# A change to a kernel

A Trainium2 kernel in raw Bass. Each change is traced through the code before it is run; then its result is given, and at the end why.

## The inputs

From the reference program:

~~~python
D_MODEL = 1024
BATCH = 1
SEQ = 1024
DEPTH = 2
GRID_W = 64
CTX_LEN = 256
N_EVEN = (DEPTH + 1) // 2
N_ODD = DEPTH // 2
RET_HEADS = 4
RET_DK = 128
RET_DV = 128
RET_CHUNK = 128
CONV_CH = D_MODEL // 2
CONV_WIDTH = 31
MLA_HEADS = 8
MLA_Q_LORA = D_MODEL // 2
MLA_KV_LORA = D_MODEL // 4
MLA_NOPE = 128
MLA_ROPE = 64
MLA_V = 128
MLA_QK = MLA_NOPE + MLA_ROPE
ATTN_BLOCK = 128
N_EXPERTS = 16
EC_CAPACITY_FACTOR = 2
EXPERT_FF = 1024
ROPE_BASE = 10000.0
EPS = 1e-6
A_QK = RET_HEADS * RET_DK
A_V = RET_HEADS * RET_DV
EVEN_SPLIT = (A_QK, 2 * A_QK, 2 * A_QK + A_V, 2 * A_QK + 2 * A_V, 2 * A_QK + 3 * A_V, 2 * A_QK + 3 * A_V + CONV_CH)
EVEN_IN = 2 * A_QK + 3 * A_V + 2 * CONV_CH
EVEN_MIX = A_V + CONV_CH
ODD_SPLIT = (MLA_Q_LORA, MLA_Q_LORA + MLA_KV_LORA)
ODD_IN = MLA_Q_LORA + MLA_KV_LORA + MLA_ROPE
ODD_MIX = MLA_HEADS * MLA_V
kernel_name = "hybrid_retention_conv_mla_ecmoe_dit"
~~~

The reference program's inputs, by name, type and shape:

~~~text
x: float32 [1, 1024, 1024]
c: float32 [1, 1024]
ctx: float32 [1, 256, 1024]
c_ctx: float32 [1024]
mod_w: float32 [2, 1024, 6144]
mod_b: float32 [2, 6144]
norm1_g: float32 [2, 1024]
norm2_g: float32 [2, 1024]
ev_w_in: float32 [1, 1024, 3584]
ret_decay_f: float32 [1, 4]
ret_decay_b: float32 [1, 4]
ret_gn_g: float32 [1, 512]
conv_w: float32 [1, 31, 512]
conv_b: float32 [1, 512]
conv_ln_g: float32 [1, 512]
conv_ln_b: float32 [1, 512]
ev_w_out: float32 [1, 1024, 1024]
od_w_in: float32 [1, 1024, 832]
mla_q_a_g: float32 [1, 512]
mla_kv_a_g: float32 [1, 256]
mla_w_uq: float32 [1, 512, 1536]
mla_w_ukv: float32 [1, 256, 2048]
mla_qk_g_q: float32 [1, 192]
mla_qk_g_k: float32 [1, 192]
od_w_out: float32 [1, 1024, 1024]
router_w: float32 [2, 1024, 16]
moe_w_gate: float32 [2, 16, 1024, 1024]
moe_w_up: float32 [2, 16, 1024, 1024]
moe_w_down: float32 [2, 16, 1024, 1024]
~~~

## The kernel

This version passes the check below. Parts that the changes do not touch are left out, as marked.

~~~python
from contextlib import ExitStack
import concourse.bass as bass
from concourse import mybir
F32 = mybir.dt.float32
F32R = mybir.dt.float32r
U32 = mybir.dt.uint32
ALU = mybir.AluOpType
ACT = mybir.ActivationFunctionType
AX = mybir.AxisListType
P = 128
D = 1024
KD = D // P
SEQ = 1024
CTX = 256
XT = SEQ // P
# ... lines 16 to 19 left out
BANK = 512
# ... lines 21 to 38 left out
ROPE = 64
QKD = NOPE + ROPE
QL = 512
KVL = 256
KEYT = NT
NE = 16
# ... lines 45 to 50 left out
PIECES = 6
HALVES = 2 * PIECES
# ... lines 53 to 56 left out
class Signals:
    def __init__(self, nc, stage):
        self.nc, self.stage, self.held = nc, stage, []
    def __call__(self, name):
        s = self.nc.alloc_semaphore(self.stage + "_" + name)
# ... lines 62 to 74 left out
        self.ring, self.at = ring, at
# ... lines 76 to 148 left out
        self.at = {(kind, n): i for i, (n, kind, _) in enumerate(self.pieces)}
# ... lines 150 to 164 left out
def front(nc, io, g, conv):
    with ExitStack() as st:
        tile = tiles_of(nc, st, "fr")
        sem = Signals(nc, "fr")
        f = Front()
        at = nc.sbuf_base
# ... lines 171 to 177 left out
        raw = [tile(f"raw{b}", [P, 4 * BANK]) for b in range(2)]
# ... lines 179 to 193 left out
        raw_in, x_in, cs_in = sem.pair("raw_in"), sem.pair("x_in"), sem.pair("cs_in")
# ... lines 195 to 202 left out
        hi_set, lo_set, half_free = sem("hi_set"), sem("lo_set"), sem("half_free")
# ... lines 204 to 221 left out
        with nc.Block() as block:
            @block.sync
            def _(sp):
# ... lines 225 to 236 left out
                def load_raw(i):
                    n, kind, _ = f.pieces[i]
                    if i >= 2:
                        last, last_kind, _ = f.pieces[i - 2]
                        if last_kind == "w":
                            sp.wait_ge(lo_set, last + 1)
# ... lines 243 to 248 left out
                    sp.dma_start(raw[i % 2][:, :], src).then_inc(raw_in[i % 2], 16)
# ... lines 250 to 325 left out
            def _(pe):
# ... lines 327 to 337 left out
                def products(s, b):
# ... lines 339 to 345 left out
                    elif t == 0:
                        pe.wait_ge(lo_set, m + 1)
# ... lines 348 to 359 left out
                    for i, (k, n) in enumerate(order):
                        if s == 0 and i == 8:
                            pe.wait_ge(lo_set, m + 1)
# ... lines 363 to 400 left out
                for s in range(f.STEPS):
# ... lines 402 to 406 left out
                    if 0 <= j < f.MODS:
                        i = f.at["mod", j]
                        pe.wait_ge(raw_in[i % 2], f.arrived("mod", j)[1])
# ... lines 410 to 413 left out
            def _(act):
# ... lines 415 to 421 left out
                def high_w(m):
                    b, n = f.arrived("w", m)
                    act.wait_ge(raw_in[b], n)
                    if m >= 3:
                        c, half = divmod(m - 3, 2)
                        if half:
                            act.wait_ge(prod, NT * (c + 1))
                        else:
                            act.wait_ge(half_free, c + 1)
                    nc.scalar.copy(whi[m % 3][:, :, :], slot(b)).then_inc(hi_set, 1)
                def high_h(t):
                    act.wait_ge(h_turned, t + 2)
                    nc.scalar.copy(hh[t][:, :, :], g.psum[:, 0:2, :].rearrange("p a (k n) -> p (a k) n", n=P)).then_inc(hh_set, 1)
                def evacuate(s):
# ... lines 436 to 453 left out
                    if c == 3:
                        nc.scalar.activation(dst, src, ACT.Copy, scale=HD ** -0.5).then_inc(evac, 1)
                    elif c < 5:
                        nc.scalar.copy(dst, src).then_inc(evac, 1)
                    else:
                        nc.scalar.activation(dst, src, ACT.Silu).then_inc(evac, 1)
                def copy_turned(s):
# ... lines 461 to 466 left out
                    else:
                        if s - 2 in QK:
                            act.wait_ge(turned_out[s % 2], stored(QK, s - 2))
                        nc.scalar.copy(turned_to[s % 2], g.psum[:, 5 + s % 2, :]).then_inc(turn_copied, 1)
# ... lines 471 to 474 left out
                nc.scalar.copy(gain, g.psum[:, 0:2, :].rearrange("p a n -> p (a n)")).then_inc(gain_set, 1)
                square(0)
                for n in range(2):
                    act.wait_ge(spread, 3 + 2 * n)
                    nc.scalar.copy(brow[0][:, n * BANK:(n + 1) * BANK], g.psum[:, 4 + n, :]).then_inc(b_set, 1)
# ... lines 480 to 498 left out
            def _(dve):
# ... lines 500 to 512 left out
                def first_low(n):
                    dve.wait_ge(hh_set, n + 1)
                    nc.vector.tensor_tensor(hl[0][:, 4 * n:4 * n + 4, :], g.psum[:, n, :].rearrange("p (k n) -> p k n", n=P),
                                            hh[0][:, 4 * n:4 * n + 4, :].bitcast(F32), ALU.subtract).then_inc(hl_set, 1)
# ... lines 517 to 519 left out
                def scale(t):
                    b, m = t % 2, int(t >= XT)
                    dve.wait_ge(rstd_set, 2 * t + 2)
                    if t == XT:
                        dve.wait_ge(a_made, 3)
                    if t == 1:
                        dve.wait_ge(spread, 1)
                    else:
                        dve.wait_ge(h_turned, t)
                    nc.vector.scalar_tensor_tensor(h[b], x[b], rstd[b][:, 0:1], arow[m], ALU.mult, ALU.mult).then_inc(scaled, 1)
                    dve.wait_ge(scaled, t + 2)
                    nc.vector.tensor_tensor(h[b], h[b], brow[m], ALU.add).then_inc(h_set, 1)
                def low_h(t):
                    dve.wait_ge(hh_set, t + 2)
                    nc.vector.tensor_tensor(hl[t][:, :, :], g.psum[:, 0:2, :].rearrange("p a (k n) -> p (a k) n", n=P),
                                            hh[t][:, :, :].bitcast(F32), ALU.subtract).then_inc(hl_set, 1)
                def low_w(m):
                    b, _ = f.arrived("w", m)
                    dve.wait_ge(hi_set, m + 1)
                    nc.vector.tensor_tensor(wlo[m % 3][:, :, :], slot(b), whi[m % 3][:, :, :].bitcast(F32),
                                            ALU.subtract).then_inc(lo_set, 1)
# ... lines 541 to 627 left out
def retention(nc, io, g, conv):
    with ExitStack() as st:
        tile = tiles_of(nc, st, "re")
        sem = Signals(nc, "re")
# ... lines 632 to 670 left out
        def hs(x, h, at=0):
            return x[:, at + h * HD:at + (h + 1) * HD]
        with nc.Block() as block:
# ... lines 674 to 774 left out
            def _(dve):
# ... lines 776 to 784 left out
                nc.vector.tensor_tensor(lg[:, :], lg[:, :], lga[:, :], ALU.subtract).then_inc(setup, 1)
# ... lines 786 to 913 left out
            def _(act):
# ... lines 915 to 928 left out
                nc.scalar.activation(decay[:, :], lg[:, :], ACT.Exp, scale=float(P)).then_inc(tables_made, 1)
                act.wait_ge(ln_in, 16)
                def cut(i):
# ... lines 932 to 934 left out
                    nc.scalar.copy(ys[:, :].rearrange("p (j n) -> p j n", j=4), conv.y[:, :, c0:c0 + P]).then_inc(c_cut, 1)
# ... lines 936 to 947 left out
                for i in range(NT):
# ... lines 949 to 953 left out
                    nc.scalar.activation(yn[:, :], g.psum[:, 6, :], ACT.Identity, bias=cnm[:, 0:1],
                                         scale=crs[:, 0:1]).then_inc(c_normed, 1)
# ... lines 956 to 968 left out
def mixer_out(nc, io, g, layer):
# ... lines 970 to 974 left out
    with ExitStack() as st:
        tile = tiles_of(nc, st, f"mo{layer}")
        sem = Signals(nc, f"mo{layer}")
# ... lines 978 to 997 left out
        wh_set, wl_set = sem("wh_set"), sem("wl_set")
# ... lines 999 to 1027 left out
        with nc.Block(no_gpsimd_drain=True) as block:
# ... lines 1029 to 1086 left out
            def _(pe):
# ... lines 1088 to 1097 left out
                def output(a, c, ks):
                    for k in ks:
                        if a.t == 0 and c == 0 and k % 2 == 0:
                            pe.wait_ge(wl_set, k // 2 + 1)
# ... lines 1102 to 1180 left out
                pe.wait_ge(wh_set, 1)
# ... lines 1182 to 1186 left out
            def _(dve):
                dve.sem_inc(split, 2)
                def low_w(n, c):
                    dve.wait_ge(wh_set, n + 1)
                    if even and n < 2:
                        for k in range(2 * n, 2 * n + 2):
                            last = nc.vector.scalar_tensor_tensor(wl[:, k, :], g.ring[:, k * D:(k + 1) * D], gn[:, k:k + 1],
                                                                  wh[:, k, :].bitcast(F32), ALU.mult, ALU.subtract)
                    else:
                        last = nc.vector.tensor_tensor(w_low[:, c], g.ring[:, c], w_high[:, c].bitcast(F32), ALU.subtract)
                    last.then_inc(wl_set, 1)
                def low(a):
                    dve.wait_ge(high_set, a.t + 1)
                    nc.vector.tensor_tensor(mix_low[a.b][:, :], mix[a.b], mix_high[a.b][:, :].bitcast(F32),
                                            ALU.subtract).then_inc(split, 1)
# ... lines 1202 to 1310 left out
            def _(act):
# ... lines 1312 to 1314 left out
                def high_w(n, c):
                    if even and n < 2:
                        for k in range(2 * n, 2 * n + 2):
                            last = nc.scalar.activation(wh[:, k, :], g.ring[:, k * D:(k + 1) * D], ACT.Copy,
                                                        scale=gn[:, k:k + 1])
                    else:
                        last = nc.scalar.copy(w_high[:, c], g.ring[:, c])
                    last.then_inc(wh_set, 1)
                def copy_r(a):
                    act.wait_ge(r_turned, a.t + 2)
                    act.wait_ge(split, a.t + 1)
                    nc.scalar.copy(mix[a.b][:, 0:HALF], g.psum[:, 0, :]).then_inc(mix_set, 1)
                def high(a):
# ... lines 1328 to 1331 left out
                    nc.scalar.copy(mix_high[a.b][:, :], mix[a.b]).then_inc(high_set, 1)
                turned_bank = g.psum[:, 5:7, :].rearrange("p a n -> p (a n)")
                def copy_b(s):
# ... lines 1335 to 1337 left out
                    nc.scalar.copy(aT, turned_bank).then_inc(bT_set, 1)
                def copy_a(p, n=None):
# ... lines 1340 to 1345 left out
                    nc.scalar.copy(aT[:, c], turned_bank[:, c]).then_inc(aT_set, 1)
                def copy_aff(q):
# ... lines 1348 to 1351 left out
                    nc.scalar.copy(g.affT[r, c0:c0 + P], g.psum[0:NE, 7, P:2 * P]).then_inc(affT_set, 1)
# ... lines 1353 to 1405 left out
def load_half(sp, io, g, expert, m):
# ... lines 1407 to 1409 left out
    sp.dma_start(g.ring[:, c0:c0 + w], rows(io["moe_w"], expert * PIECES + i)[:, b * w:(b + 1) * w]
                 ).then_inc(g.half_in[m], 16)
def load_later(sp, io, g, part):
    w = KD * (QL + KVL + ROPE)
    if part == 0:
        for j in range(4):
            c = slice(j * w // 4, (j + 1) * w // 4)
            sp.dma_start(g.ring[:, c], io["od_w_in"][:, c]).then_inc(g.later_in[j], 16)
        sp.dma_start(g.ring[:, w:w + D], io["norm1_g"][1].partition_broadcast(P)).then_inc(g.later_rows_in, 16)
    else:
        for m, which in enumerate((SC1, SH1)):
# ... lines 1421 to 1426 stand in the diff
        nr = self.nr = 32 * (3 - layer) - NE
        self.val, self.idx = tile("val", [nr, CAPX]), tile("idx", [nr, CAPX], U32)
# ... lines 1429 to 1437 left out
    def weights(self, sp):
        for m in range(HALVES):
            load_half(sp, self.io, self.g, self.layer * NE, m)
    def sort(self, dve):
        nc, g, ctx, val, idx, rank, both = self.nc, self.g, self.ctx, self.val, self.idx, self.rank, self.both
# ... lines 1443 to 1471 left out
        nc.vector.scalar_tensor_tensor(step[:, :], ia, float(-half), ib, ALU.add, ALU.subtract).then_inc(chosen, 1)
# ... lines 1473 to 1486 left out
    def turn(self, pe):
        nc, g = self.nc, self.g
        pe.wait_ge(self.rank_set, 6 if self.ctx else 4)
# ... lines 1490 to 1506 left out
def experts(nc, io, g, layer):
    ctx = layer == 0
    acc = io["x1_d"] if layer == 0 else io["out"]
    base = 16 * NE * layer
    with ExitStack() as st:
        tile = tiles_of(nc, st, f"ex{layer}")
        sem = Signals(nc, f"ex{layer}")
        whi = [tile(f"whi{n}", [P, 4, BANK], F32R) for n in range(RING)]
        wlo = [tile(f"wlo{n}", [P, 4, BANK], F32R) for n in range(RING)]
        carve = Carve(g.ring, PIECES * PIECE)
# ... lines 1517 to 1522 left out
        hi_set, lo_set, half = sem("hi_set"), sem("lo_set"), sem("half")
# ... lines 1524 to 1526 left out
        if ctx:
            xc, xcT = g.xc, tile("xcT", [P, KD, CAPC])
            silc, hc = tile("silc", [P, 2, P]), tile("hc", [P, 2, P])
# ... lines 1530 to 1535 stand in the diff
            return g.ring[:, i * PIECE:(i + 1) * PIECE].rearrange("p (k n) -> p k n", k=KD)
        def known(e):
            return isinstance(e, int)
        with nc.Block(no_gpsimd_drain=True) as block:
            @block.sync
            def _(sp):
                sp.dma_start(grow[:, :], mod_row(io["mod_d"], 0, layer, G2)).then_inc(row_in, 16)
                if ctx:
# ... lines 1544 to 1547 left out
                with sp.Fori(0, NE - 1) as e:
                    for m in range(HALVES):
                        sp.wait_ge(lo_set, HALVES * e + (m + 1))
                        if ctx:
                            settle(sp, g)
                            sp.wait_ge(c_read, 3 * e + (ORDER[m][0] // 2 + 1))
                        load_half(sp, io, g, e + (layer * NE + 1), m)
                if layer == 0:
                    sp.wait_ge(lo_set, HALVES * (NE - 1) + TAKEN[1])
                    settle(sp, g)
                    sp.wait_ge(c_read, 3 * (NE - 1) + 1)
                    settle(sp, g)
                    load_later(sp, io, g, 0)
                    sp.wait_ge(lo_set, HALVES * (NE - 1) + TAKEN[3])
                    settle(sp, g)
                    sp.wait_ge(c_read, 3 * (NE - 1) + 2)
# ... lines 1564 to 1566 left out
            def _(pool):
# ... lines 1568 to 1570 left out
                def add(dst, idx, e, src, done):
                    pool.indirect_dma_start(dst, bass.IndirectOffsetOnAxis(ap=idx[:, e:e + 1], axis=0), src[:, :], None,
                                            compute_op=ALU.add).then_inc(done, 16)
                def tokens(e):
                    pool.wait_ge(x_turned, e)
                    gather(xs, g.idx_x, e, g.xs_in)
# ... lines 1577 to 1594 stand in the diff
            @block.tensor
            def _(pe):
                def turn_x(e):
                    pe.wait_ge(g.xs_in, 16 * (e + 1) + base)
                    last = transpose_tile(nc, g, 4, xs)
                    if ctx:
                        pe.wait_ge(g.xc_in, 16 * (e + 1))
                        if not (known(e) and e < 2):
                            pe.wait_ge(yc_set, e - 1)
# ... lines 1604 to 1621 left out
                def context_up(e, j):
# ... lines 1623 to 1632 left out
                    last.then_inc(c_read, 1)
                def context_down(e):
# ... lines 1635 to 1641 left out
                    last.then_inc(c_read, 1)
                def products(e, m):
                    i, b = ORDER[m]
                    pe.wait_ge(lo_set, HALVES * e + m + 1)
# ... lines 1646 to 1658 left out
                    for k in range(4):
                        for first, (x, w) in enumerate(((hi, whi), (hi, wlo), (lo, whi))):
# ... lines 1661 to 1663 left out
                    last.then_inc(half, 1)
                def step(e, final=False):
                    for m in range(HALVES):
# ... lines 1667 to 1673 stand in the diff
                        if m == 7 and not final:
                            turn_x(e + 1)
                        if m == 8:
                            turn_h(e, 1)
                        if ctx and m == 9:
                            turn_c(e, final)
# ... lines 1680 to 1685 left out
                step(NE - 1, final=True)
            @block.scalar
            def _(act):
                def high(e, m):
                    i, b = ORDER[m % HALVES]
                    act.wait_ge(g.half_in[m % HALVES], 16 * (e + m // HALVES + 1) + base)
                    if m >= RING or not (known(e) and e == 0):
                        act.wait_ge(half, HALVES * e + m - RING + 1)
                    nc.scalar.copy(whi[m % RING][:, :, :], slot(i)[:, 4 * b:4 * b + 4, :]).then_inc(hi_set, 1)
                def silu(e, i):
                    act.wait_ge(half, HALVES * e + 2 * i + 2)
# ... lines 1697 to 1704 left out
                def copy_xc(e):
                    act.wait_ge(x_turned, e + 1)
                    nc.scalar.copy(xcT[:, :, :], g.psum[:, 7, 256:512].rearrange("p (k n) -> p k n", k=KD)).then_inc(xc_set, 1)
# ... lines 1708 to 1711 left out
                def silu_c(e):
                    act.wait_ge(c_read, 3 * e + 2)
# ... lines 1714 to 1717 left out
                def copy_hc(e):
                    act.wait_ge(c_turned, e + 1)
                    nc.scalar.copy(hcT[:, :, :], g.psum[:, 7, 256:512].rearrange("p (k n) -> p k n", k=2)).then_inc(c_hT, 1)
                def step(e, final=False):
# ... lines 1722 to 1734 left out
                    if ctx:
                        if not final:
                            copy_xc(e + 1)
                        copy_hc(e)
                    if not final:
                        for m in range(HALVES, HALVES + RING):
                            high(e, m)
                for m in range(RING):
                    high(0, m)
                high_x(0)
                if ctx:
                    copy_xc(0)
                step(0)
# ... lines 1748 to 1753 stand in the diff
                    i, b = ORDER[m % HALVES]
                    dve.wait_ge(hi_set, HALVES * e + m + 1)
                    n = m % RING
                    nc.vector.tensor_tensor(wlo[n][:, :, :], slot(i)[:, 4 * b:4 * b + 4, :], whi[n][:, :, :].bitcast(F32),
                                            ALU.subtract).then_inc(lo_set, 1)
# ... lines 1759 to 1764 left out
                def low_x(e):
                    for b in range(2):
                        dve.wait_ge(xh_set, 2 * e + b + 1)
                        c = slice(4 * b, 4 * b + 4)
                        nc.vector.tensor_tensor(xl[:, c, :], g.psum[:, 4 + b, :].rearrange("p (k n) -> p k n", k=4),
                                                xh[:, c, :].bitcast(F32), ALU.subtract).then_inc(x_set, 1)
                def low_h(e, q):
                    dve.wait_ge(hh_set, 2 * e + q + 1)
                    c = slice(4 * q, 4 * q + 4)
                    nc.vector.tensor_tensor(hl[:, c, :], g.psum[:, q, :].rearrange("p (k n) -> p k n", k=4),
                                            hh[:, c, :].bitcast(F32), ALU.subtract).then_inc(hl_set, 1)
# ... lines 1776 to 1781 left out
                def out(e, n):
                    dve.wait_ge(half, HALVES * e + 11 + n)
# ... lines 1784 to 1788 left out
                def out_c(e):
                    dve.wait_ge(c_read, 3 * e + 3)
                    if not (known(e) and e == 0):
                        dve.wait_ge(c_out, 16 * e)
                    nc.vector.scalar_tensor_tensor(yc[:, :], g.psum[:, 7, 0:256], g.gate_c[:, bass.ds(e, 1)], growc[:, :],
                                                   ALU.mult, ALU.mult).then_inc(yc_set, 1)
                def step(e, final=False):
                    for i in range(3):
                        low(e, 4 + 2 * i)
                        gated(e, i)
                        low(e, 5 + 2 * i)
                    low_h(e, 0)
                    low(e, 10)
                    gated(e, 3)
                    low(e, 11)
                    if ctx:
                        gated_c(e)
                    if not final:
                        low_x(e + 1)
                    low_h(e, 1)
                    if not final:
                        low(e, 12)
                        low(e, 13)
# ... lines 1812 to 1820 stand in the diff
                    low(0, m)
                low_x(0)
                for m in range(2, RING):
                    low(0, m)
                dve.wait_ge(row_in, 80 if ctx else 16)
                step(0)
# ... lines 1827 to 1832 stand in the diff
    OF_HEAD = XT + NT
    ORDER = [0, 1, 8, 2, 9, 3, 4, 5, 6, 7]
    AHEAD = 3
# ... lines 1836 to 1838 left out
    def __init__(self):
# ... lines 1840 to 1846 left out
        at = {step[:1] + step[2:]: s for s, step in enumerate(self.steps) if step[1] == 0}
# ... lines 1848 to 1856 left out
        for i in range(AH * XT // 2):
            a, at = 2 * i, 5 * i - self.AHEAD
# ... lines 1859 to 1874 left out
def latent_attention(nc, io, g):
    hd = Heads()
    down_w = QL + KVL + ROPE
    w_in_n = KD * down_w
    chunks = ((0, 512), (512, 1024), (1024, TOK))
    with ExitStack() as st:
        tile = tiles_of(nc, st, "la")
        sem = Signals(nc, "la")
        def ringed(name, shape, first):
            return nc.alloc_sbuf_tensor_at("la_" + name, shape, F32R, offset=g.ring_at + 4 * first)
        rows_at = g.later_rows
        up_at = rows_at + 4 * D + 2 * w_in_n
        sets = [0, rows_at + 4 * D]
        qh, ql, kh, kl = ([ringed(f"{n}{s}", shape, sets[s] + first) for s in range(2)]
                          for n, shape, first in (("qh", [P, 2, SEQ], 0), ("ql", [P, SEQ], 2 * SEQ),
                                                  ("kh", [P, 2, TOK], 3 * SEQ), ("kl", [P, 2, TOK], 3 * SEQ + 2 * TOK)))
        v_at = 3 * SEQ + 4 * TOK
        assert sets[0] + v_at + TOK <= rows_at
# ... lines 1893 to 1900 stand in the diff
        uq = [g.ring[:, up_at + 4 * QKD * b:up_at + 4 * QKD * (b + 1)].rearrange("p (k n) -> p k n", k=4) for b in range(2)]
        made_dump = g.ring[:, up_at + 8 * QKD:up_at + 9 * QKD]
        at = nc.sbuf_base
        arena = tile("arena", [P, 6 * D])
        assert nc.sbuf_base == at + 24 * D
        x = [arena[:, b * D:(b + 1) * D] for b in range(2)]
        hh, hl = ([nc.alloc_sbuf_tensor_at(f"la_{n}{b}", [P, KD, P], F32R, offset=at + 4 * D * (2 + 2 * m + b))
                   for b in range(2)] for m, n in enumerate(("hh", "hl")))
        prob = [arena[:, b * TOK:(b + 1) * TOK] for b in range(4)]
        prob += [g.ring[:, a:a + TOK] for a in (rows_at, rows_at + TOK, low_at[1] + TOK, low_at[1] + 2 * TOK)]
        assert rows_at + 2 * TOK <= low_at[0] and low_at[1] + 3 * TOK <= up_at
        oT = [arena[:, 4 * TOK + s * BANK:4 * TOK + (s + 1) * BANK] for s in range(2)]
        cq = tile("cq", [P, XT, QL])
# ... lines 1914 to 1916 left out
        at = nc.sbuf_base
# ... lines 1918 to 1921 left out
        pTh, pTl = ([nc.alloc_sbuf_tensor_at(f"la_{n}{b}", [P, BANK], F32R, offset=at + 4 * first)
                     for b, first in enumerate(firsts)]
                    for n, firsts in (("pTh", (0, BANK)), ("pTl", (D, D + QL + KVL))))
# ... lines 1925 to 1928 left out
        pe_in = [tile(f"pe_in{b}", [P, ROPE]) for b in range(2)]
        kpg, qpg, ta, tb = (tile(n, [P, ROPE]) for n in ("kpg", "qpg", "ta", "tb"))
# ... lines 1931 to 1934 left out
        ss, hm, hr = (g.ring[:, small_at + 4 * n:small_at + 4 * n + 3] for n in range(3))
        hrq = [g.ring[:, small_at + 12 + XT * s:small_at + 12 + XT * (s + 1)] for s in range(2)]
# ... lines 1937 to 1943 stand in the diff
        lat_sq, lat_root, cn_set, lat_turned, ch_set, c_set = (sem(n) for n in (
            "lat_sq", "lat_root", "cn_set", "lat_turned", "ch_set", "c_set"))
# ... lines 1946 to 1948 left out
        made, out_set, sq_set, chain, hi_set, lo_set = (sem(n) for n in (
            "made", "out_set", "sq_set", "chain", "hi_set", "lo_set"))
# ... lines 1951 to 1976 left out
        with nc.Block() as block:
            @block.sync
            def _(sp):
# ... lines 1980 to 2012 left out
                for h in range(AH):
# ... lines 2014 to 2020 left out
                    if h == AH - 1:
                        sp.wait_ge(scored, XT * (AH - 1))
                        settle(sp, g)
                        sp.dma_start(g.ring[:, 0:WOUT], io["od_w_out"]).then_inc(g.wout_in, 16)
# ... lines 2025 to 2033 left out
            def _(pe):
# ... lines 2035 to 2039 left out
                def down(p, bank, c0, width, free, done):
                    b = p % 2
                    if p:
                        pe.wait_ge(free, p if bank == 3 else xs_at[p])
# ... lines 2044 to 2052 stand in the diff
                    last.then_inc(done, 1)
                def turn_lat(p):
                    pe.wait_ge(cn_set, p + 1)
# ... lines 2056 to 2107 left out
                def sums(tile):
# ... lines 2109 to 2111 left out
                    if k == 0 and n:
                        pe.wait_ge(o_set, n)
                    for i, (w, p) in enumerate(((vh, pTh), (vl, pTh), (vh, pTl))):
# ... lines 2115 to 2121 stand in the diff
                for p in range(NT + 2):
                    queries, keys = hd.first[p]
                    latent = p < NT and order[p] < XT
                    if 1 <= p < NT - 1:
                        turn_h(p + 1)
                    if latent:
                        down(p, 2, 0, QL, latq_out, q_sum)
                    elif p < NT:
                        down(p, 3, QL, KVL + ROPE, latkv_out, kv_sum)
# ... lines 2131 to 2142 left out
                for slot in hd.SLOTS:
# ... lines 2144 to 2148 left out
                    for n, c in hd.pieces.get(slot, ()):
                        if c == 0:
                            if n % XT == 0:
                                pe.wait_ge(lo_set, hd.OF_HEAD * (n // XT + 1))
# ... lines 2153 to 2158 left out
                            last.then_inc(scored, 1)
                    tile = hd.tile(slot - 1)
                    if tile is not None:
# ... lines 2162 to 2170 stand in the diff
                        act.wait_ge(lat_sq, p - 2)
                    elif p:
                        act.wait_ge(squared, p)
                    nc.scalar.activation(dump, x[p % 2], ACT.Square, accum_out=ssq[p % 2][:, :]).then_inc(squared, 1)
                def high_h(p):
# ... lines 2176 to 2178 left out
                    nc.scalar.copy(hh[p % 2][:, :, :].rearrange("p k n -> p (k n)"),
                                   g.psum[:, 0:2, :].rearrange("p a n -> p (a n)")).then_inc(hh_set, 1)
                def latent_q(p):
# ... lines 2182 to 2186 left out
                    nc.scalar.copy(lat[:, 0:QL], g.psum[:, 2, :]).then_inc(latq_out, 1)
                def latent_kv(p):
# ... lines 2189 to 2199 left out
                    nc.scalar.copy(lat[:, QL:], g.psum[:, 3, 0:KVL]).then_inc(latkv_out, 1)
                def high_c(p):
# ... lines 2202 to 2205 left out
                    nc.scalar.copy(ckh[:, t, :], g.psum[:, 6, 0:KVL]).then_inc(ch_set, 1)
                def high_up(h):
# ... lines 2208 to 2210 left out
                    nc.scalar.copy(ukvh[:, :, :], ukv[:, :, :]).then_inc(kvh_set, 1)
                def place(s):
                    turn, make = hd.turn(s), hd.make(s)
                    act.wait_ge(out_set, s + 1)
                    if turn is not None:
# ... lines 2216 to 2219 left out
                        nc.scalar.copy(dst[:, :, cols(t)], turned_to(turn)).then_inc(hi_set, 1)
# ... lines 2221 to 2227 left out
                def high_p(tile):
# ... lines 2229 to 2231 left out
                    nc.scalar.copy(pTh[tile % 2][:, :], g.psum[:, turn_bank(tile), :]).then_inc(ph_set, 1)
                def exponents(m):
# ... lines 2234 to 2239 left out
                    nc.scalar.activation(prob[m % 8], scores(m), ACT.Exp, bias=nmax[:, 0:1],
                                         scale=hrq[m // XT % 2][:, m % XT:m % XT + 1],
                                         accum_out=esum[:, :]).then_inc(exp_set, 1)
                def normalise(m):
                    act.wait_ge(inv_set, m + 1)
                    nc.scalar.activation(prob[m % 8], prob[m % 8], ACT.Copy, scale=inv[:, 0:1]).then_inc(normed, 1)
                def out(n):
                    act.wait_ge(summed, KEYT * (n + 1))
# ... lines 2248 to 2262 stand in the diff
                    if 1 <= p < NT - 1:
                        high_h(p + 1)
                    if p + 2 < NT:
# ... lines 2266 to 2296 left out
                    if slot in hd.up:
                        high_up(hd.up[slot])
                out(hd.BATCHES - 1)
# ... lines 2300 to 2306 stand in the diff
                    b, s = p % 2, int(order[p] >= XT)
                    dve.wait_ge(x_in[b], 16 * (p // 2 + 1))
                    dve.wait_ge(rstd_set, 2 * p + 2)
                    nc.vector.scalar_tensor_tensor(x[b], x[b], rstd[b][:, 0:1], arow[s], ALU.mult, ALU.mult).then_inc(scaled, 1)
                    dve.wait_ge(scaled, p + 1)
                    nc.vector.tensor_tensor(x[b], x[b], brow[s], ALU.add).then_inc(h_set, 1)
                def low_h(p):
# ... lines 2314 to 2316 left out
                    nc.vector.tensor_tensor(hl[p % 2][:, :, :].rearrange("p k n -> p (k n)"),
                                            g.psum[:, 0:2, :].rearrange("p a n -> p (a n)"),
                                            hh[p % 2][:, :, :].rearrange("p k n -> p (k n)").bitcast(F32),
                                            ALU.subtract).then_inc(hl_set, 1)
# ... lines 2321 to 2328 left out
                def low_c(p):
                    t = order[p]
                    dve.wait_ge(ch_set, p + 1)
                    nc.vector.tensor_tensor(ckl[:, t, :], g.psum[:, 6, 0:KVL], ckh[:, t, :].bitcast(F32),
                                            ALU.subtract).then_inc(c_set, 1)
                def low_up(h):
                    dve.wait_ge(kvh_set, h + 1)
                    nc.vector.tensor_tensor(ukvl[:, :, :], ukv[:, :, :], ukvh[:, :, :].bitcast(F32), ALU.subtract).then_inc(kvl_set, 1)
                def take(s):
                    turn, make = hd.turn(s), hd.make(s)
                    dve.wait_ge(made, s + 1)
                    if s >= 3:
                        dve.wait_ge(hi_set, s - 2)
                        if hd.steps[s - 3][0] == "k":
                            dve.wait_ge(lo_set, s - 2)
                    c = slice(256 if make is None else first_col(make), 256 if turn is None else 512)
                    nc.vector.tensor_copy(taken[:, s % 3, c], g.psum[:, bank(s), c]).then_inc(out_set, 1)
                def low(s):
# ... lines 2347 to 2352 left out
                    if kind == "k":
                        nc.vector.tensor_tensor(vl[b][:, t, :], taken[:, turn % 3, P:2 * P], vh[b][:, t, :].bitcast(F32),
                                                ALU.subtract)
                        nc.vector.tensor_tensor(kl[b][:, :, cols(t)], turned_to(turn), kh[b][:, :, cols(t)].bitcast(F32),
                                                ALU.subtract).then_inc(lo_set, 1)
                    else:
                        nc.vector.tensor_tensor(ql[b][:, cols(t)], turned_to(turn)[:, 0, :],
                                                qh[b][:, 0, cols(t)].bitcast(F32), ALU.subtract)
                        nc.vector.tensor_tensor(qh[b][ROPE:P, 1, cols(t)], turned_to(turn)[ROPE:P, 1, :],
                                                qh[b][ROPE:P, 1, cols(t)].bitcast(F32),
                                                ALU.subtract).then_inc(lo_set, 1)
                def low_p(tile):
# ... lines 2365 to 2367 left out
                    nc.vector.tensor_tensor(pTl[tile % 2][:, :], g.psum[:, turn_bank(tile), :],
                                            pTh[tile % 2][:, :].bitcast(F32), ALU.subtract).then_inc(pl_set, 1)
# ... lines 2370 to 2377 left out
                def inverse(m):
                    dve.wait_ge(exp_set, m + 1)
                    if m:
                        dve.wait_ge(normed, m)
# ... lines 2382 to 2396 stand in the diff
                dve.wait_ge(gq_set, 1)
                nc.vector.tensor_tensor(gq[:, 0:NOPE], gq[:, 0:NOPE], gk[:, 0:NOPE], ALU.mult).then_inc(gq_set, 1)
                low_h(1)
                dve.wait_ge(a_made, 2)
                scale(2)
                for p in range(NT + 2):
# ... lines 2403 to 2406 left out
                    if 1 <= p < NT - 2:
                        scale(p + 2)
# ... lines 2409 to 2417 left out
                for s in hd.tail:
                    take(s)
                    low(s)
                for slot in hd.SLOTS:
# ... lines 2422 to 2428 left out
                    if slot in hd.beside:
                        take(hd.beside[slot])
                        low(hd.beside[slot])
                    if slot in hd.up:
# ... lines 2433 to 2442 stand in the diff
                    if p >= 2:
                        pool.wait_ge(scaled, p - 1)
# ... lines 2445 to 2448 left out
                def latent_root(p):
# ... lines 2450 to 2453 left out
                    nc.gpsimd.tensor_scalar(lms[:, 0:1], lss[:, 0:1], 1.0 / QL, EPS, ALU.mult, ALU.add).then_inc(lat_root, 1)
                    nc.gpsimd.tensor_scalar(lms[:, 1:2], lss[:, 1:2], 1.0 / KVL, EPS, ALU.mult, ALU.add).then_inc(lat_root, 1)
                    pool.wait_ge(lat_root, 3 * p + 2)
                    nc.gpsimd.tensor_tensor(lrs[:, :], lms[:, :], g.mhalf[:, 0:2], ALU.pow).then_inc(lat_root, 1)
                def rope(signal, n, out, src, t):
                    sn = cs[:, t, ROPE:2 * ROPE].rearrange("p (a s m) -> p a s m", a=2, s=2)
                    sv, tv = (y.rearrange("p (a s m) -> p a s m", a=2, s=2) for y in (src, tb[:, :]))
                    nc.gpsimd.tensor_tensor(ta[:, :], src, cs[:, t, 0:ROPE], ALU.mult).then_inc(signal, 1)
# ... lines 2462 to 2467 left out
                    else:
                        nc.gpsimd.tensor_tensor(out.rearrange("p (c n) -> p c n", c=2),
                                                ta[:, :].unsqueeze(1).to_broadcast([P, 2, ROPE]),
                                                tb[:, :].unsqueeze(1).to_broadcast([P, 2, ROPE]), ALU.add).then_inc(signal, 1)
# ... lines 2472 to 2480 left out
                def step(make):
# ... lines 2482 to 2489 left out
                    if kind == "k":
# ... lines 2491 to 2498 left out
                        nc.gpsimd.tensor_scalar(twice.rearrange("p (c n) -> p c n", c=2),
                                                kbase[:, t, :].unsqueeze(1).to_broadcast([P, 2, ROPE]), hr[:, b:b + 1], None,
                                                ALU.mult).then_inc(chain, 1)
                    else:
# ... lines 2503 to 2507 left out
                        nc.gpsimd.tensor_tensor(qpg[:, :], pe, gq[:, NOPE:], ALU.mult).then_inc(chain, 1)
                        pool.wait_ge(chain, n + 3)
# ... lines 2510 to 2517 stand in the diff
                pool.wait_ge(gq_set, 2)
                for p in range(NT + 2):
# ... lines 2520 to 2536 left out
class Shared:
    def __init__(self, nc, st):
# ... lines 2539 to 2545 left out
        self.ident_in, self.mhalf_set = nc.alloc_semaphore("ident_in"), nc.alloc_semaphore("mhalf_set")
        self.tick = nc.alloc_semaphore("tick")
        self.wout_in = nc.alloc_semaphore("wout_in")
# ... lines 2549 to 2554 stand in the diff
        tile = self.tile
        self.ring_at = self.nc.sbuf_base
        self.ring = tile("ring", [P, EVC * 2 * PW])
# ... lines 2558 to 2560 left out
        self.idx_s = tile("idx_s", [P, NE], U32)
# ... lines 2562 to 2583 left out
def lay_out(inputs, np):
# ... lines 2585 to 2597 left out
    def rope(dim, pad):
# ... lines 2599 to 2604 left out
        ctx = np.concatenate([np.ones((pad, dim)), np.zeros((pad, dim))], axis=1)
# ... lines 2606 to 2657 left out
~~~

## The check

Each version is built for the chip and then run in the instruction-level simulator with its race detector on. The run must end, and the outputs must be finite and agree with the reference within bounds. A version can fail by a data race, a semaphore race, a deadlock, NaN or inf, wrong values, a read of memory that it has not written, or a refusal by the build. The simulator fills memory that was never written with NaN and refuses most reads of bytes that still belong to an earlier tile.

## Change 1, to the kernel above

~~~diff
--- before.py
+++ after.py
@@ -1421,6 +1421,14 @@
             for s in range(2):
                 a = g.later_rows + (2 * s + m) * D
                 sp.dma_start(g.ring[:, a:a + D], mod_row(io["mod_d"], s, 1, which)).then_inc(g.later_rows_in, 16)
+def latent_weights(nc, g, prefix):
+    w = QL + KVL + ROPE
+    raw = g.ring[:, 0:KD * w].rearrange("p (k n) -> p k n", k=KD)
+    at = g.later_rows + 4 * D
+    high, low = (nc.alloc_sbuf_tensor_at(prefix + n, [P, KD, w], F32R, offset=g.ring_at + 4 * (at + m * KD * w))
+                 for m, n in enumerate(("wih", "wil")))
+    return raw, high, low
+APART = 6
 class Routing:
     def __init__(self, nc, io, g, layer, tile, sem):
         self.nc, self.io, self.g, self.layer, self.ctx = nc, io, g, layer, layer == 0
@@ -1530,6 +1538,7 @@
             hcT = tile("hcT", [P, 2, P])
             yc, growc = tile("yc", [P, 256]), tile("growc", [P, 256])
             xc_set = sem("xc_set")
+            raw_in, in_high, in_low = latent_weights(nc, g, "ex_")
             c_read, c_sil, c_h, c_turned, c_hT, yc_set, c_out = (
                 sem("c_" + n) for n in ("read", "sil", "h", "turned", "hT", "y", "out"))
         def slot(i):
@@ -1577,18 +1586,22 @@
                     if ctx:
                         gather(xc, g.idx_c, e, g.xc_in)
                 segments = acc.rearrange("t (s c) -> (t s) c", c=256)
+                def add_context(e):
+                    pool.wait_ge(yc_set, e + 1)
+                    if e:
+                        pool.wait_ge(c_out, 16 * e)
+                    add(segments, g.idx_s, e, yc, c_out)
                 for e in range(NE):
                     if e + 1 < NE:
                         tokens(e + 1)
-                    if ctx:
-                        pool.wait_ge(yc_set, e + 1)
-                        if e:
-                            pool.wait_ge(c_out, 16 * e)
-                        add(segments, g.idx_s, e, yc, c_out)
+                    if ctx and e + 1 < NE:
+                        add_context(e)
                     pool.wait_ge(y_set, 2 * e + 2)
                     if e:
                         pool.wait_ge(acc_out, 16 * e)
                     add(acc, g.idx_x, e, ys, acc_out)
+                if ctx:
+                    add_context(NE - 1)
                 pool.wait_ge(acc_out, 16 * NE)
                 if ctx:
                     pool.wait_ge(c_out, 16 * NE)
@@ -1667,7 +1680,7 @@
                         products(e, m)
                         if ctx and m in (3, 7):
                             context_up(e, m // 4)
-                        if ctx and m == 10:
+                        if ctx and m == (11 if final else 10):
                             context_down(e)
                         if m == 4:
                             turn_h(e, 0)
@@ -1748,6 +1761,12 @@
                 with act.Fori(1, NE - 1) as e:
                     step(e)
                 step(NE - 1, final=True)
+                if ctx:
+                    act.wait_ge(c_read, 3 * NE)
+                    act.wait_ge(lo_set, HALVES * NE)
+                    for k in range(KD):
+                        act.wait_ge(g.later_in[k // 2], 16)
+                        nc.scalar.copy(in_high[:, k, :], raw_in[:, k, :]).then_inc(g.wih_set, 1)
             @block.vector
             def _(dve):
                 def low(e, m):
@@ -1812,9 +1831,11 @@
                     out(e, 0)
                     if not final:
                         low(e, 14)
-                    if ctx:
+                    if ctx and not final:
                         out_c(e)
                     out(e, 1)
+                    if ctx and final:
+                        out_c(e)
                     if not final:
                         low(e, 15)
                 for m in range(2):
@@ -1827,6 +1848,11 @@
                 with dve.Fori(1, NE - 1) as e:
                     step(e)
                 step(NE - 1, final=True)
+                if ctx:
+                    for k in range(APART):
+                        dve.wait_ge(g.wih_set, k + 1)
+                        nc.vector.tensor_tensor(in_low[:, k, :], raw_in[:, k, :], in_high[:, k, :].bitcast(F32),
+                                                ALU.subtract).then_inc(g.wil_set, 1)
         sem.release()
 class Heads:
     LAG = 2
@@ -1893,8 +1919,7 @@
         vh = [ringed(f"vh{s}", [P, KEYT, P], a + v_at) for s, a in enumerate(sets)]
         low_at = [rows_at + 4 * D - TOK, sets[1] + v_at + TOK]
         vl = [ringed(f"vl{s}", [P, KEYT, P], a) for s, a in enumerate(low_at)]
-        wih, wil = (ringed(n, [P, KD, down_w], rows_at + 4 * D + m * w_in_n) for m, n in enumerate(("wih", "wil")))
-        raw_w = g.ring[:, 0:w_in_n].rearrange("p (k n) -> p k n", k=KD)
+        raw_w, wih, wil = latent_weights(nc, g, "la_")
         gain = g.ring[:, w_in_n:w_in_n + D]
         arow, brow = ([g.ring[:, rows_at + (2 * s + m) * D:rows_at + (2 * s + m + 1) * D] for s in range(2)]
                       for m in range(2))
@@ -1937,7 +1962,7 @@
         nraw, nmax, esum, inv = (g.ring[:, small_at + 28 + n:small_at + 29 + n] for n in range(4))
         x_in = sem.pair("x_in")
         a_made, small_in, gq_set, cs_in = (sem(n) for n in ("a_made", "small_in", "gq_set", "cs_in"))
-        wh_set, wl_set, wlp_set = sem("wh_set"), sem("wl_set"), sem("wlp_set")
+        wl_set = sem("wl_set")
         squared, rstd_set, scaled, h_set = sem("squared"), sem("rstd_set"), sem("scaled"), sem("h_set")
         h_turned, hh_set, hl_set = sem("h_turned"), sem("hh_set"), sem("hl_set")
         q_sum, kv_sum, latq_out, latkv_out = sem("q_sum"), sem("kv_sum"), sem("latq_out"), sem("latkv_out")
@@ -2044,9 +2069,10 @@
                     pe.wait_ge(hl_set, p + 1)
                     for k in range(KD):
                         if p == 0:
-                            pe.wait_ge(wl_set, min(k, 4) + 1)
-                            if k > 4:
-                                pe.wait_ge(wlp_set, k - 4)
+                            if k < APART:
+                                pe.wait_ge(g.wil_set, k + 1)
+                            else:
+                                pe.wait_ge(wl_set, k - APART + 1)
                         for n, (a, w) in enumerate(((hh, wih), (hh, wil), (hl, wih))):
                             last = nc.tensor.matmul(g.psum[:, bank, 0:width], a[b][:, k, :], w[:, k, c0:c0 + width],
                                                     start=(k == 0 and n == 0), stop=(k == KD - 1 and n == 2))
@@ -2115,7 +2141,6 @@
                         last = nc.tensor.matmul(g.psum[:, 7, :], w[s][:, k, :], p[b][:, :],
                                                 start=(k == 0 and i == 0), stop=(k == KEYT - 1 and i == 2))
                     last.then_inc(summed, 1)
-                pe.wait_ge(wh_set, 1)
                 turn_idle(nc, g, 7, 36)
                 turn_h(0)
                 turn_idle(nc, g, 7, 12)
@@ -2162,9 +2187,6 @@
                         sums(tile)
             @block.scalar
             def _(act):
-                def high_w(k):
-                    act.wait_ge(g.later_in[k // 2], 16)
-                    nc.scalar.copy(wih[:, k, :], raw_w[:, k, :]).then_inc(wh_set, 1)
                 def square(p):
                     act.wait_ge(x_in[p % 2], 16 * (p // 2 + 1))
                     if p > 2:
@@ -2248,15 +2270,9 @@
                     if n >= 2:
                         act.wait_ge(o_out[n % 2], 16 * (n // 2))
                     nc.scalar.copy(oT[n % 2], g.psum[:, 7, :]).then_inc(o_set, 1)
-                for k in range(2):
-                    high_w(k)
                 square(0)
                 square(1)
-                for k in range(2, 5):
-                    high_w(k)
                 high_h(0)
-                for k in range(5, KD):
-                    high_w(k)
                 for p in range(NT + 2):
                     queries, keys = hd.first[p]
                     latent = p < NT and order[p] < XT
@@ -2300,7 +2316,7 @@
             @block.vector
             def _(dve):
                 def low_w(k):
-                    dve.wait_ge(wh_set, k + 1)
+                    dve.wait_ge(g.wih_set, k + 1)
                     nc.vector.tensor_tensor(wil[:, k, :], raw_w[:, k, :], wih[:, k, :].bitcast(F32),
                                             ALU.subtract).then_inc(wl_set, 1)
                 def scale(p):
@@ -2382,15 +2398,12 @@
                     nc.vector.reciprocal(inv[:, :], esum[:, :]).then_inc(inv_set, 1)
                 dve.wait_ge(g.later_rows_in, 80)
                 nc.vector.scalar_tensor_tensor(arow[0], arow[0], 1.0, gain, ALU.add, ALU.mult).then_inc(a_made, 1)
-                low_w(0)
-                low_w(1)
+                for k in range(APART, KD):
+                    low_w(k)
                 dve.wait_ge(a_made, 1)
                 scale(0)
-                low_w(2)
+                scale(1)
                 low_h(0)
-                low_w(3)
-                low_w(4)
-                scale(1)
                 nc.vector.scalar_tensor_tensor(arow[1], arow[1], 1.0, gain, ALU.add, ALU.mult).then_inc(a_made, 1)
                 dve.wait_ge(small_in, 64)
                 nc.vector.tensor_scalar(gq[:, :], gq[:, :], QKD ** -0.5, None, ALU.mult).then_inc(gq_set, 1)
@@ -2433,10 +2446,6 @@
                         low_up(hd.up[slot])
             @block.gpsimd
             def _(pool):
-                def low_w(k):
-                    pool.wait_ge(wh_set, k + 1)
-                    nc.gpsimd.tensor_tensor(wil[:, k, :], raw_w[:, k, :], wih[:, k, :].bitcast(F32),
-                                            ALU.subtract).then_inc(wlp_set, 1)
                 def root(p):
                     b = p % 2
                     pool.wait_ge(squared, p + 1)
@@ -2510,8 +2519,6 @@
                         rope(chain, n + 3, twice, qpg[:, :], t)
                 root(0)
                 root(1)
-                for k in range(5, KD):
-                    low_w(k)
                 root(2)
                 pool.wait_ge(small_in, 64)
                 pool.wait_ge(cs_in, 16)
@@ -2549,6 +2556,7 @@
         self.wout_count = [48, 80]
         self.later_in = [nc.alloc_semaphore(f"later_in{j}") for j in range(4)]
         self.later_rows, self.later_rows_in = 3 * SEQ + 5 * TOK, nc.alloc_semaphore("later_rows_in")
+        self.wih_set, self.wil_set = nc.alloc_semaphore("wih_set"), nc.alloc_semaphore("wil_set")
         self.xs_in, self.xc_in = nc.alloc_semaphore("xs_in"), nc.alloc_semaphore("xc_in")
         self.half_in = [nc.alloc_semaphore(f"half_in{j}") for j in range(HALVES)]
     def after_front(self):
~~~

### Trace

**1. The diff, hunk by hunk.**
- `latent_weights`: views of `g.ring` for the raw weight, plus F32R tensors `wih` and `wil` placed over the ring; `APART = 6`.
- Experts setup: under `ctx`, makes `raw_in, in_high, in_low`.
- Pool: the last `add_context` moves behind the last `add(acc, ...)`.
- PE: the last expert's `context_down` moves from m=10 to m=11.
- Scalar tail: eight copies into `in_high`, signalling `g.wih_set`.
- Vector: the last `out_c` follows `out(e, 1)`; then six subtractions into `in_low`, signalling `g.wil_set`.
- Latent attention: the same addresses; scalar's and Pool's weight work goes; vector does k=6,7 on `wl_set`; PE waits on both; `scale(1)` moves earlier.
- `Shared`: two lasting semaphores.

**2. Addresses.** QL+KVL+ROPE = 512+256+64 = 832, so the raw weight is words 0..6656. There are XT=8 image tiles and 256 context tokens, so TOK=1280 and `later_rows` = 3072+6400 = 9472. Four rows end at 13568. The high part is 13568..20224 and the low part 20224..26880. This equals the old `rows_at + 4 * D + m * w_in_n`, so the latent layout is unchanged. A slot has 8·512 = 4096 words; six slots end at 24576, where `Carve` begins.

**3. Does `in_high` overwrite expert weights still in use?** It covers the end of slot 3, and slot 4 up to 20224. Readers are `high` on scalar, `low` on vector, and the context products on PE. Scalar first runs `act.wait_ge(c_read, 3 * NE)` and `act.wait_ge(lo_set, HALVES * NE)`, that is 48 and 192. Vector makes four lows before step 0, twelve per step for 15 steps, and eight (4..11) in the last: 4+180+8 = 192. The whole count therefore means every slot read by vector and scalar has ended, `high` included because each `low` waits on `hi_set`. c_read rises three times per expert, the last in `context_down(15)`. Both thresholds are reachable and cover all three readers.

**4. Are the raw bytes there?** `load_later` part 0 moves quarters of 1664 words, two k each, to `later_in[j]`. Scalar waits on `later_in[k // 2]` for 16 before slice k; the Trainium skill says the full 16 is what means landed. The rows fill 9472..13568 and stop where `in_high` starts. The loads wait only on `lo_set` and `c_read` values reached before scalar's tail, so no cycle appears. Vector reads the same raw slice only after `g.wih_set` k+1, which scalar raises after its own wait.

**5. Does `in_low` reach the carve?** Slice k ends at 20224+832(k+1). k=4 ends at 24384, k=5 at 25216, k=7 at 26880. So the sixth slice takes 640 words of the carve. The order of the carve is in left-out lines 1517 to 1522. If those words are `ys`, the accumulate DMA of the last expert could still be reading them. If they are the 1024 words of `xs`, the last `turn_x(15)` finished in expert 14, before c_read 48. A 1024-word first item ends at 25600, which admits k=5 (25216) and not k=6 (26048). That fits `APART = 6`, but the printed lines do not prove it; this stays a residual doubt.

**6. Slices 6 and 7.** They are written in latent attention, over carve words 25216..26880. Pool ends the expert block with waits for `acc_out` 256 and `c_out` 256, so the output DMAs have landed before the block closes. That closes the question.

**7. Pool and the moved context add.** At e=0 Pool fetches tokens 1, waits `yc_set` 1 and adds context 0. At e=14 it adds context 14, bringing c_out to 240 on completion. At e=15 it waits y_set 32 and adds the image rows, then waits yc_set 16 and c_out 240 and adds context 15. Vector's `out_c(15)` waits c_out 240, already issued at e=14. Vector does `out(15,1)` before `out_c(15)`, so y_set 32 does not need `out_c(15)`. No cycle. The two kinds of add could already overlap, since the image add has no wait on `c_out`, so the swapped order opens no new kind of overlap.

**8. PE's last expert.** `products(15, 11)` raises half to 192 and then `context_down(15)` runs. `out(15,1)` waits 180+12 = 192 and does not need `context_down(15)`. `out_c(15)` waits c_read 48. `copy_hc(15)` still follows `turn_c` at m=9. Its bank-7 columns 0:256 are read by `out_c` only after c_read. The move delays the context product and loses no dependency. Scalar's tail waits after `step(15, final=True)`, so it cannot hold back `copy_hc`.

**9. Latent attention's waits.** At p=0, PE takes `g.wil_set` 1..6 for k=0..5 and `wl_set` 1..2 for k=6,7. Vector supplies exactly two `wl_set` increments from `range(APART, KD)`. `wh_set` and `wlp_set` lose both waiters and setters; `low_w` now waits `g.wih_set` 7 and 8, both reached. `g.wil_set` has the single producer vector and the high part is complete at block end. Could `sem.release()` clear them? They come from `nc.alloc_semaphore` in `Shared`, not from the stage's `Signals`.

**10. `scale(1)` before `low_h(0)`.** It needs rstd_set 4, from `root(1)`, which needs squared 2, from `square(1)`; scalar issues both squares first and Pool both roots first. It needs `scaled` 2 only after its own first instruction. Nothing among these waits on `low_h(0)`. It writes x[1], while `turn_h(0)` reads x[0]. `arow[0]` is ready by a_made 1, and the old code also ran it before `arow[1]` was made.

**11. Bytes written under one name, read under another.** PE reads `la_wih`, and `la_wil` slices 0..5, which are written as `ex_wih` and `ex_wil`. Both have offset `g.ring_at + 4 * (at + m * KD * w)`, shape [P, KD, w] and dtype F32R, so the bytes and the rounding match. No later tile is written over them between. Whether a check works by name rather than address is not shown; by address every slice is written before its read. The two prefixes give distinct names, and `ctx` holds for layer 0 alone, so `ex_` is used once.

**12. Operand legality.** Scalar copies SBUF F32 to F32R; vector subtracts with the high part bitcast to F32, in the old form. All of it is SBUF and no SBUF storage grows. Pool keeps no weight work.

**13. Weighing.** The counts 192, 48, 8, 6 and 2 close exactly, and no wait forms a cycle. The riskiest access is `in_low[:, 5, :]` over the carve, with the aliasing by name second. The high-part overwrite is closed by `act.wait_ge(lo_set, HALVES * NE)` and `act.wait_ge(c_read, 3 * NE)`. The forecast is a pass, with the carve order as the main reservation.

Verdict before the run: it passes the check (chance of passing: 75 in 100).

### Result

The version read memory that it had not written, or went out of bounds.

~~~text
RuntimeError: Attempt to read data for sbuf tensor la_wih_9585 (id: 156) accessed memory that's potentially conflicting with
  - ex_wih_7592 (line 1428, 
~~~

## Trying a fix

The message is cut after `(line 1428, `. It refuses a read through `la_wih_9585` (id 156) because the bytes conflict with `ex_wih_7592`. Line 1428 is the `high, low = (nc.alloc_sbuf_tensor_at(...` statement that the change adds in `latent_weights`. The expert block calls it with "ex_" and writes all eight high slices through `in_high`. Latent attention calls it again with "la_", gets a second tensor at the same offset, and reads slices that this tensor never wrote. The simulator keeps bytes to the tensor that wrote them, so step 11's equality by address does not help. The `wil` pair has the same slip: slices 0 to 5 are written as `in_low`. The repair must give writer and readers one pair of tensors; storing the first pair in `g` covers both without extra copies.

~~~diff
--- before.py
+++ after.py
@@ -1539,5 +1539,5 @@
             yc, growc = tile("yc", [P, 256]), tile("growc", [P, 256])
             xc_set = sem("xc_set")
-            raw_in, in_high, in_low = latent_weights(nc, g, "ex_")
+            raw_in, in_high, in_low = g.latent = latent_weights(nc, g, "ex_")
             c_read, c_sil, c_h, c_turned, c_hT, yc_set, c_out = (
                 sem("c_" + n) for n in ("read", "sil", "h", "turned", "hT", "y", "out"))
@@ -1920,5 +1920,5 @@
         low_at = [rows_at + 4 * D - TOK, sets[1] + v_at + TOK]
         vl = [ringed(f"vl{s}", [P, KEYT, P], a) for s, a in enumerate(low_at)]
-        raw_w, wih, wil = latent_weights(nc, g, "la_")
+        raw_w, wih, wil = g.latent
         gain = g.ring[:, w_in_n:w_in_n + D]
         arow, brow = ([g.ring[:, rows_at + (2 * s + m) * D:rows_at + (2 * s + m + 1) * D] for s in range(2)]
~~~

One call now makes the pair, so PE and vector read the tensors that the expert block wrote; vector adds low slices 6 and 7 to the same `wil`. Addresses, space and counts stay. The repair needs `experts` for layer 0 to be built before `latent_attention`, which is likely, and the placed tensors to outlive the stage. A race of `in_low` slice 5 with the carve may still hide behind the first fault. A pass is likelier than not. Chance of passing: 83 in 100.

The patched version passed the check.

The run confirms that one shared pair of tensors cures the fault for the check; the patched version was not run on a chip. The patch only quiets the check: it adds no order, moves no byte and gives up no part of the change. The forecast guessed, from left-out lines, that layer 0's `experts` is built first and that the placed tensors outlive their stage; the pass agrees. The `wil` half was not tested alone. `latent_weights` now has one call, so `prefix` takes one value.

## Why change 1 failed

The check's description gives the rule: most reads of bytes that still belong to an earlier tile are refused. Equal offset, shape and dtype do not make two allocations one tile.

Before the change, `high_w` and both `low_w` functions wrote the pair inside latent attention, through the same `wih` and `wil` that its readers used. By the code the shared addresses hold the same F32R values either way.

On a chip. Only the checker objects to this; by the code and the pages no harm to the result on a chip follows (not run).

The trace in hindsight. Step 11 went wrong. It saw the two names, then rested on "by address every slice is written before its read" and left open whether the check goes by name, though the check's description, printed above the trace, answers that. Step 13 ranked this doubt second to the carve.

The carve doubt of step 5 is no fault that the check found: the patched version keeps `APART = 6` and the same addresses, and passes.

Step 4 called the raw loads' waits reached before scalar's tail and saw no cycle; that agrees with the pass of the patched version, which keeps them.

To carry over. When a change parts the write of an SBUF buffer from its reads, or places a second tensor over the bytes, check that each read goes through the allocation that last wrote them, or a view of it; equal offset, shape and dtype under two allocations do not satisfy this simulator.
